# A change to a kernel

A Trainium2 kernel in raw Bass. Each change is traced through the code before it is run; then its result is given, and at the end why.

## The inputs

From the reference program:

~~~python
D_MODEL = 1024
BATCH = 1
SEQ = 256
DEPTH = 2
CTX_LEN = 256
GRID_W = 64
HEAD_DIM = 64
N_GROUPS = 4
GROUP_W = D_MODEL // N_GROUPS
MIX_W = N_GROUPS * GROUP_W
HEADS_PER_GROUP = GROUP_W // HEAD_DIM
CHUNK = 128
DIFF_D = HEAD_DIM // 2
NA_ROWS = 8
NA_COLS = 16
NA_QCOLS = 16
NA_KCOLS = 32
N_EXPERTS = 16
EXPERT_FF = D_MODEL
CAPACITY_FACTOR = 2
ROPE_BASE = 10000.0
EPS = 1e-6
DIFF_Q_BLOCK = 128
A_END = 2 * GROUP_W
B_END = A_END + GROUP_W
C_END = B_END + 3 * GROUP_W
IN_W = C_END + 3 * GROUP_W
A_HEADS = 4
A_DK = 128
A_DV = 256
A_QK = A_HEADS * A_DK
A_V = A_HEADS * A_DV
GATE_SOFT_CAP = 15.0
B_HEADS = 8
B_DK = 128
B_DV = 128
B_WIDTH = B_HEADS * B_DK
CONV_K = 4
CHUNK_2 = 64
D_FF = ((8 * D_MODEL // 3 + 255) // 256) * 256
DEEPNORM_ALPHA = (2.0 * DEPTH) ** 0.25
DEEPNORM_BETA = (8.0 * DEPTH) ** -0.25
LN_EPS = 1e-5
RMS_EPS = 1e-6
IN_SIZES = (A_QK, A_QK, A_V, A_V, A_HEADS, A_HEADS, 3 * B_WIDTH, B_WIDTH, B_HEADS, B_HEADS, D_MODEL, D_MODEL)
def setup_inputs(seed=0):
    out = dict(first_inputs(seed))
    for name, value in second_inputs(seed + 1).items():
        if name != "x":
            out[name + "_2"] = value
    return out
def setup_inputs(seed=0):
    import zlib
    import numpy as np
    out = dict(_drawn_inputs(seed))
    spreads = {}
    factors = {'norm1_g': 6.06,
     'norm2_g': 5.556,
     'head_out_g': 5.506,
     'sgu_b': 8.0,
     'diff_qn_g': 8.0,
     'diff_kn_g': 8.0,
     'diff_lambda': 3.91,
     'na_qn_g': 8.0,
     'na_kn_g': 8.0,
     'na_rpb': 8.0,
     'b_igate_2': 200.0,
     'g_mlstm_norm_2': 200.0,
     'g_gdn_norm_2': 8.0,
     'b_fgate_2': 3.101}
    for name, (base, spread) in spreads.items():
        noise = np.random.default_rng([zlib.crc32(name.encode()), seed]).standard_normal(out[name].shape)
        drawn = base * np.exp(spread * noise) if base else spread * noise
        out[name] = jnp.asarray(drawn.astype(out[name].dtype))
    for name, factor in factors.items():
        out[name] = (out[name] * factor).astype(out[name].dtype)
    return out
~~~

## The kernel

This version passes the check below. Parts that the changes do not touch are left out, as marked.

~~~python
import math
from collections import Counter
from contextlib import ExitStack, contextmanager
import concourse.bass as bass
import numpy as np
from concourse import mybir
ALU = mybir.AluOpType
ACT = mybir.ActivationFunctionType
F32 = mybir.dt.float32
AXX = mybir.AxisListType.X
P = 128
D = 1024
KT = D // P
SEQ = 256
DEPTH = 2
GRID_W = 64
HEADS = 4
HD = 64
DIFF_D = 32
NA_COLS = 16
N_EXP = 16
CAP = 2 * SEQ // N_EXP
ROPE_BASE = 10000.0
EPS = 1e-6
LN_EPS = 1e-5
IN_W = 2304
BAND = 2 * GRID_W - 1
# ... lines 28 to 33 stand in the diff
EXPERT_SLOTS = [(4, 5, 3, 0, 1, 2), (4, 5, 2, 3, 0, 1)]
PRE_CHUNKS = 19
ALL = tuple(range(BANKS))
DENSE, RULE, SIDE = (0, 1), (2, 3, 4, 5), (6, 7)
ARENA = 28632
NEG = -1e30
A_U, A_V, B_Z, C_Q, C_K, D_Q, D_K, C_V, D_V = 0, 256, 512, 768, 1024, 1280, 1536, 1792, 2048
W_A, W_B, W_CQ, W_CV, W_DQ, W_DV = 0, 512, 768, 1280, 1536, 2048
A_DK, A_DV = 128, 256
B_HEADS = 8
D_FF = 2816
FT = D_FF // P
N_IN = 9240
ALPHA = (2.0 * DEPTH) ** 0.25
W2_QA, W2_KA, W2_VA, W2_OA, W2_I, W2_F = 0, 512, 1024, 2048, 3072, 3076
W2_QKV, W2_Z, W2_BETA, W2_A, W2_GA, W2_GB = 3080, 6152, 7176, 7184, 7192, 8216
class Count:
    def __init__(self, name, eng):
        self.name, self.eng, self.per_turn = name, eng, {}
        self.base, self.local = Counter(), Counter()
        self.turn = None
        self.nth, self.taken = list(range(BANKS)), Counter()
    def due(self, what, n=1):
        self.local[what] += n
        v = self.base[what] + self.local[what]
        return v if self.turn is None else self.turn * self.per_turn[what] + v
    def unit(self, k=1, lane=ALL):
        for _ in range(k):
            b = lane[self.taken[lane] % len(lane)]
            self.taken[lane] += 1
            n = self.nth[b]
            self.nth[b] += BANKS
        return n
    def uses(self, n):
        v = n // BANKS + 1
        return v if self.turn is None else self.turn * (self.per_turn["unit"] // BANKS) + v
    @contextmanager
    def loop(self, turns, per_turn):
        self.per_turn = per_turn
        self.base.update(self.local)
        self.local = Counter()
        before = list(self.nth)
        with self.eng.Fori(0, turns) as turn:
            self.turn = turn
            yield turn
            self.turn = None
        for what, n in self.local.items():
            assert per_turn[what] == n, (self.name, what, n)
            self.base[what] += n * turns
        if self.nth != before:
            assert all(n - b == per_turn["unit"] for n, b in zip(self.nth, before)), (self.name, before, self.nth)
            self.nth = [n + per_turn["unit"] * (turns - 1) for n in self.nth]
        self.local = Counter()
def expert_turn(ns):
    turn = {"unit": 32, "chunk_used": 24, "xgc_ready": 4, "xg_used": 4, "vector_step": 8 * (ns - 1),
            "hid_silu": 8, "down_part": 8}
    turn.update({f"chunk{s}": 64 for s in range(RING)})
    return turn
def bc(ap, axis, shape):
    return ap.unsqueeze(axis).broadcast_to(shape)
def constants():
    f = np.float32
    n, c = np.arange(SEQ), np.arange(HD)
    wn = 2 * np.pi * np.outer(n, n) % (2 * np.pi * SEQ) / SEQ
    wn = 2 * np.pi * (np.outer(n, n) % SEQ) / SEQ
    wc = 2 * np.pi * (np.outer(c, c) % HD) / HD
    scale = 1.0 / math.sqrt(SEQ * HD)
    seq_dft = np.concatenate([np.cos(wn), np.sin(wn)], 1)
    two = np.eye(2)
    head_dft = np.concatenate([np.kron(two, np.cos(wc)), -np.kron(two, np.sin(wc))], 1) * scale
    half = DIFF_D // 2
    inv = (1.0 / (f(ROPE_BASE) ** (np.arange(0, half, 2, dtype=f) / f(half)))).astype(f)
    row = ((n // GRID_W).astype(f)[:, None] * inv).astype(f)
    col = ((n % GRID_W).astype(f)[:, None] * inv).astype(f)
    cos = np.concatenate([np.cos(row), np.cos(row), np.cos(col), np.cos(col)], 1)
    sin = np.concatenate([-np.sin(row), np.sin(row), -np.sin(col), np.sin(col)], 1)
    rope = np.concatenate([cos, sin], 1)
    qc = np.arange(P) % GRID_W
    kc = np.arange(SEQ) % GRID_W
    w0 = np.clip(qc - NA_COLS // 2, 0, GRID_W - NA_COLS)[:, None]
# ... lines 114 to 124 left out
    out = {
        "fold": np.concatenate([fold(64), fold(32), np.tile(np.eye(32), (4, 1))[:, 0:2]], 1),
        "seq_dft": seq_dft, "head_dft": head_dft, "rope": rope, "window": window,
        "ident": np.eye(P), "ones": np.ones((P, P)), "slots": slots, "pick": pick,
# ... lines 129 to 168 left out
def build(nc, A, out, gate_scratch, band):
    with ExitStack() as ctx:
        ring = ctx.enter_context(nc.sbuf_tensor("ring", [P, RING * KT * CN], F32))
        arena = ctx.enter_context(nc.sbuf_tensor("arena", [P, ARENA], F32))
# ... lines 173 to 186 left out
        ident, ones = view(0, 128), view(128, 4)
# ... lines 188 to 191 left out
        U = lambda n: bank[n % BANKS]
# ... lines 193 to 199 left out
        SGUT = m["sgu_t"].rearrange("p (h q) -> p h q", h=HEADS)
# ... lines 201 to 249 left out
        mm = nc.tensor.matmul
        def turn(o, i):
            k = i.shape[0]
            return nc.tensor.transpose(o, i, ident[0:k, 0:k])
# ... lines 254 to 481 left out
        def _(eng):
# ... lines 483 to 503 left out
            get(ident, A["c_ident"], "rows_in")
# ... lines 505 to 610 left out
        def bank_for(lane=ALL):
            u = pe.unit(lane=lane)
            if u >= BANKS:
                nc.tensor.wait_ge(free[u % BANKS], pe.uses(u - BANKS))
            return u
# ... lines 616 to 630 left out
        def product(o, lhs, rhs, kt, start=True, stop=True, pairs=(), singles=(), halves=()):
            for k in range(kt):
# ... lines 633 to 637 left out
                last = mm(o, lhs(k), rhs(k), start=start and k == 0, stop=stop and k == kt - 1)
# ... lines 639 to 642 left out
        def halved(us, rows, lhs, rhs, half):
            for c in range(2):
                for i in range(KT // 2):
                    k = half * (KT // 2) + i
                    g = k % 2
                    last = mm(U(us[c])[g * rows:(g + 1) * rows, :], lhs(k), rhs(i, c), start=(k < 2), stop=(k >= KT - 2))
# ... lines 649 to 665 left out
        def _(eng):
            for l in range(DEPTH):
# ... lines 668 to 676 left out
                def ada(j, lane=ALL):
                    w = slot[next_chunk(PRE_SLOTS[l])]
                    u = rows_of[j] = bank_for(lane)
                    for k in range(KT):
                        g = k % 4
                        last = mm(U(u)[32 * g:32 * g + 32, :], m["silu_c"][:, 2 * k:2 * k + 32], w[:, k, :],
# ... lines 683 to 690 left out
                def ada_fold(j, lane=ALL):
                    evacuated([rows_of[j]])
                    u = bank_for(lane)
                    for i in range(4):
                        last = mm(U(u)[:, 2 * i:2 * i + 2], ROWBUF[:, j % 2, i * P:(i + 1) * P], FOLD_ROWS,
# ... lines 696 to 715 left out
                for h in range(HEADS):
                    last = turn(U(u)[:, h * P:(h + 1) * P], SGU[:, h, :])
                last.then_inc(full[u % BANKS], 1)
                nc.tensor.wait_ge(sem["xn_ready"], pe.due("xn_ready", 4))
                ht = pe_turn_tiles(XN, 4)
                def project(w, t, at, n, singles=()):
                    u = bank_for()
                    product(U(u)[:, 0:n], lambda k: HT[:, k, t * P:(t + 1) * P], lambda k: w[:, k, at:at + n], KT,
                            singles=singles).then_inc(full[u % BANKS], 1)
                    return u
                qk, v_units = [], []
                def turn_qk(at):
                    for t in range(4):
                        nc.tensor.wait_ge(sem["qk_ready"], pe.due("qk_ready"))
                        u = bank_for()
                        for b in range(qk_from(l, t) // P, 4):
                            last = turn(U(u)[:, b * P:(b + 1) * P], PROJ[:, t, at + b * P:at + (b + 1) * P])
                        last.then_inc(full[u % BANKS], 1)
                        qk.append(u)
                for part in range(2):
                    w = slot[next_chunk(PRE_SLOTS[l])]
                    for t in range(4):
                        lo = qk_from(l, t)
                        project(w, t, lo, 512 - lo, ht if part + t == 0 else ())
                w = slot[next_chunk(PRE_SLOTS[l], 2)]
                for t in range(2):
                    v_units.append(project(w, t, 0, 512))
                turn_qk(C_Q)
                for t in range(2, 4):
                    v_units.append(project(w, t, 0, 512))
                turn_qk(D_Q)
                evacuated(qk)
                evacuated(v_units)
                todo = jobs(l)
                n = len(todo)
                def keys(t):
                    return (0, 512) if t < 2 else (SEQ, SEQ)
                def attend():
                    wt_of, score_of = {}, {}
                    def scores(i):
                        kind, t, h = todo[i]
                        k0, nk = keys(t)
                        for q in range(2 if kind == "C" else 1):
                            w = DIFF_D if kind == "C" else HD
                            r = (h % 2) * HD + q * DIFF_D
                            T = QKT[0 if kind == "C" else 1]
                            u = score_of[i] = bank_for(RULE)
                            mm(U(u)[:, 0:nk], T[r:r + w, h // 2, t * P:(t + 1) * P],
                               T[r:r + w, 2 + h // 2, k0:k0 + nk], start=True, stop=True).then_inc(full[u % BANKS], 1)
                    def turn_weights(i):
                        kind, t, h = todo[i]
                        k0, nk = keys(t)
                        if kind == "C":
                            nc.tensor.wait_ge(sem["w_diff"], pe.due("w_diff"))
                        else:
                            evacuated([score_of[i]])
                        u = wt_of[i] = bank_for(SIDE)
                        for b in range(nk // P):
                            last = turn(U(u)[:, b * P:(b + 1) * P], W[:, i % 2, b * P:(b + 1) * P])
                        last.then_inc(full[u % BANKS], 1)
                    def values(i):
                        kind, t, h = todo[i]
                        k0, nk = keys(t)
                        v = (C_V if kind == "C" else D_V) + h * HD
                        evacuated([wt_of[i]])
                        u = bank_for(SIDE)
                        for b in range(nk // P):
                            last = mm(U(u)[:, 0:HD], WT[:, i % 2, b * P:(b + 1) * P],
                                      PROJ[:, k0 // P + b, v:v + HD], start=(b == 0), stop=(b == nk // P - 1))
                        last.then_inc(full[u % BANKS], 1)
                    scores(0)
                    scores(1)
                    yield
                    for i in range(n):
                        if i + 2 < n:
                            scores(i + 2)
                        yield
                        turn_weights(i)
                        if i:
                            values(i - 1)
# ... lines 796 to 807 stand in the diff
                        turned.append(u)
                    yield
                    for c in range(2):
                        if t == 0:
                            w_out[c] = slot[next_chunk(PRE_SLOTS[l], hold=c == 1)]
                        u = bank_for(DENSE)
                        for k in range(KT):
                            if c == 0 and k % 4 == 0:
                                evacuated([turned[k // 4]])
                            last = mm(U(u)[:, :], HT[:, k, t * P:(t + 1) * P], w_out[c][:, k, :],
                                      start=(k == 0), stop=(k == KT - 1))
                            if pending[0] or (c == 1 and k == 0 and t == tiles(l)[-1]):
                                last.then_inc(sem["chunk_used"], 1)
                                pending[0] = 0
                            if k == KT - 1:
                                last.then_inc(full[u % BANKS], 1)
# ... lines 824 to 833 stand in the diff
                        turned.append(u)
                    yield
                    u = bank_for(DENSE)
                    for k in range(KT):
                        if k % 4 == 0:
                            evacuated([turned[k // 4]])
                        last = mm(U(u)[:, 0:N_EXP], HT[:, k, t * P:(t + 1) * P], RW[:, k, :], start=(k == 0), stop=(k == KT - 1))
                    last.then_inc(full[u % BANKS], 1)
                    yield
                def fill():
                    yield from ada(4, DENSE)
                    yield from ada(5, DENSE)
                    w = slot[next_chunk(PRE_SLOTS[l])]
                    b_units = []
                    for t in tiles(l):
                        ada_fold(4 + t, DENSE) if t < 2 else None
                        u = bank_for(DENSE)
                        b_units.append(u)
                        for k in range(KT):
                            last = mm(U(u)[:, 0:256], HT[:, k, t * P:(t + 1) * P], w[:, k, 0:256],
                                      start=(k == 0), stop=(k == KT - 1))
                            if pending[0]:
                                last.then_inc(sem["chunk_used"], 1)
                                pending[0] = 0
                            if k == KT - 1:
                                last.then_inc(full[u % BANKS], 1)
                            if k % 4 == 3:
                                yield
                    w = slot[next_chunk(PRE_SLOTS[l])]
                    for t in tiles(l):
                        u = bank_for(DENSE)
                        for k in range(KT):
                            last = mm(U(u)[:, :], HT[:, k, t * P:(t + 1) * P], w[:, k, :], start=(k == 0), stop=(k == KT - 1))
                            if pending[0]:
                                last.then_inc(sem["chunk_used"], 1)
                                pending[0] = 0
                            if k == KT - 1:
                                last.then_inc(full[u % BANKS], 1)
                            if k % 2:
                                yield
                        if t == 0:
                            gate_rows(0)
                    if l == 0:
                        nc.tensor.wait_ge(sem["consts"], pe.due("consts", 16 * 6))
                    evacuated(b_units)
                    first = {}
                    for s in streams(l):
                        for b in range(2):
                            u = first[s, b] = bank_for(DENSE)
                            for t in range(2):
                                last = mm(U(u)[:, :], PROJ[:, 2 * s + t, B_Z + b * P:B_Z + (b + 1) * P],
                                          SEQDFT[:, t, :], start=(t == 0), stop=(t == 1))
                            last.then_inc(full[u % BANKS], 1)
                            yield
                    for s in streams(l):
                        evacuated([first[s, 0], first[s, 1]])
                        for t in range(2):
                            u = bank_for(DENSE)
                            for b in range(2):
                                for part in range(2):
                                    last = mm(U(u)[:, b * P:(b + 1) * P],
                                              PT[:, s, b, part * SEQ + t * P:part * SEQ + (t + 1) * P],
                                              HDFT[:, part * P:(part + 1) * P], start=(part == 0), stop=(part == 1))
                                    if (s, t, b, part) == (0, 0, 0, 0):
                                        last.then_inc(sem["dft_done"], 1)
                            last.then_inc(full[u % BANKS], 1)
                            yield
                    for t in tiles(l):
                        nc.tensor.wait_ge(sem["vn_ready"], pe.due("vn_ready"))
                        u = bank_for(DENSE)
                        for h in range(HEADS):
                            last = mm(U(u)[:, h * HD:(h + 1) * HD], SGUT[:, h, :],
                                      PROJ[:, t, A_V + h * HD:A_V + (h + 1) * HD], start=True, stop=True)
                        last.then_inc(full[u % BANKS], 1)
                        yield
                    for j in range(6, 10):
                        yield from ada(j, DENSE)
                        if j > 6:
                            ada_fold(j - 1, DENSE)
                    ada_fold(9, DENSE)
# ... lines 914 to 938 left out
                def gather(s):
                    nc.tensor.wait_ge(sem["sel_ready"], pe.due("sel_ready", 2))
                    for k in range(KT):
                        u = bank_for(RULE)
                        for t in range(2):
                            last = mm(U(u)[:, :].rearrange("p (b n) -> p b n", b=4), XN[:, 2 * s + t, k * P:(k + 1) * P],
# ... lines 945 to 959 left out
                with pe.loop(4, expert_turn(ns)) as g:
                    for e in range(4):
# ... lines 962 to 971 left out
                        for c in range(2):
# ... lines 973 to 977 left out
                            for j, parts in enumerate((GATE_PARTS, UP_PARTS)):
                                for i in range(4):
                                    last = mm(U(u)[:, (4 * j + i) * M:(4 * j + i + 1) * M],
# ... lines 981 to 994 left out
                for c in range(2):
                    for t in tiles(l):
# ... lines 997 to 1000 left out
                        for b in range(4):
                            last = mm(U(u)[:, :], SELT[:, s, b, (t % 2) * P:(t % 2 + 1) * P],
# ... lines 1003 to 1006 left out
            def across(row, n):
                return ident[0:n, row:row + 1].broadcast_to([n, P])
# ... lines 1009 to 1019 left out
            def by_tokens(T, pairs, before_last):
                for c in range(2):
                    w = next_slot_2()
                    for t in range(2):
# ... lines 1024 to 1027 left out
                        if kt < KT:
                            before_last()
                            last = mm(U(u)[:, :], T[:, kt, t * P:(t + 1) * P], w[:, kt, :], start=False, stop=True)
                        last.then_inc(full[u % BANKS], 1)
            for l in range(DEPTH):
# ... lines 1033 to 1053 left out
                for r in range(16):
                    last = mm(U(u)[0:8, r // 8 * SEQ:(r // 8 + 1) * SEQ], PICK[:, 7 - r % 8:15 - r % 8], SQ[:, r, :],
# ... lines 1056 to 1066 left out
                def mlstm():
                    evacuated(qk)
                    for pair in range(2):
                        u = bank_for(SIDE)
                        for j in range(2):
                            last = mm(U(u)[:, j * SEQ:(j + 1) * SEQ], across(2 * pair + j, 4), GR[0:4, M_MAX, :],
# ... lines 1073 to 1076 left out
                    for h in range(4):
                        u = bank_for(SIDE)
                        mm(U(u)[:, 0:SEQ], KA[:, h, 0:P], QA[:, h, :], start=True, stop=True)
                        mm(U(u)[:, SEQ:SEQ + P], KA[:, h, P:SEQ], QA[:, h, P:SEQ], start=True, stop=True).then_inc(full[u % BANKS], 1)
# ... lines 1081 to 1083 left out
                    for h in range(4):
                        evacuated(scored[h:h + 1])
                        u = bank_for(SIDE)
                        mm(U(u)[:, 0:257], PA[:, h, 0:P], VA[:, 0, h, :], start=True, stop=True).then_inc(full[u % BANKS], 1)
                        u = bank_for(SIDE)
                        mm(U(u)[:, 0:257], PA[:, h, P:SEQ], VA[:, 0, h, :], start=True, stop=False)
                        mm(U(u)[:, 0:257], PA[:, h, SEQ:SEQ + P], VA[:, 1, h, :], start=False, stop=True).then_inc(full[u % BANKS], 1)
# ... lines 1091 to 1103 left out
                def dense():
                    for T in (XT2, XT2, XT2, XT2, HAT):
                        if T is HAT:
                            evacuated(ha_units)
                        for c in range(2):
                            w = next_slot_2()
                            for t in range(2):
                                u = bank_for(DENSE)
                                for quarter in range(4):
                                    for k in (2 * quarter, 2 * quarter + 1):
                                        last = mm(U(u)[:, :], T[:, k, t * P:(t + 1) * P], w[:, k, :],
# ... lines 1115 to 1121 left out
                def delta(b):
# ... lines 1123 to 1125 left out
                    def four(lhs, rhs, n=4):
                        u = bank_for(RULE)
                        for i in range(n):
                            last = mm(U(u)[:, i * P:(i + 1) * P], lhs(i), rhs(i), start=True, stop=True)
# ... lines 1130 to 1138 left out
                    for r in (R_NGK, R_GQ):
                        u = bank_for(RULE)
                        for j in range(2):
                            last = mm(U(u)[:, j * SEQ:(j + 1) * SEQ], across(hs[j], 8), GR[0:8, r, :],
# ... lines 1143 to 1176 left out
                    for i in range(4):
                        second = i % 2 == 1
                        last = mm(U(u)[:, i * P:(i + 1) * P], m.attn[:, i, :], m.u[:, i, :], start=True, stop=not second)
                        if second:
                            last = mm(U(u)[:, i * P:(i + 1) * P], m.q[:, i // 2, :], m.state[:, i // 2, :],
# ... lines 1182 to 1713 left out
        def _(eng):
# ... lines 1715 to 1727 left out
                v.reciprocal(SST[:, 0:nt], SST[:, 0:nt]).then_inc(sem["vector_step"], 1)
                nc.vector.wait_ge(sem["vector_step"], dv.due("vector_step"))
# ... lines 1730 to 1745 left out
                            add.then_inc(sem["vector_step"], 1)
                            nc.vector.wait_ge(sem["vector_step"], dv.due("vector_step"))
# ... lines 1748 to 1752 left out
                    nc.vector.wait_ge(sem["vector_step"], dv.due("vector_step"))
                u = dv.unit()
                nc.vector.wait_ge(full[u % BANKS], dv.uses(u))
                v.tensor_copy(MOD, bc(U(u)[:, 44:92], 2, [P, 48, 2])).then_inc(sem["vector_step"], 1)
                nc.vector.wait_ge(sem["vector_step"], dv.due("vector_step"))
                v.tensor_copy(COLS, U(u)[:, 0:44]).then_inc(free[u % BANKS], 1)
                nc.vector.wait_ge(free[u % BANKS], dv.uses(u))
                ts(COLS[:, 20:22], COLS[:, 20:22], 1.0 - lam_init, None, ALU.mult).then_inc(sem["vector_step"], 1)
                nc.vector.wait_ge(sem["vector_step"], dv.due("vector_step"))
# ... lines 1762 to 1774 left out
                    stt(GAIN[i], MOD[:, 24 * i + 8:24 * i + 16, :], 1.0, bc(g, 2, [P, KT, 2]), ALU.add, ALU.mult).then_inc(sem["vector_step"], 1)
                    nc.vector.wait_ge(sem["vector_step"], dv.due("vector_step"))
# ... lines 1777 to 1793 left out
                tt(SCR[:, 1400:1464].rearrange("p (a c) -> p a c", a=2), lr[:, :, 0, :], lr[:, :, 1, :], ALU.mult).then_inc(sem["vector_step"], 1)
                nc.vector.wait_ge(sem["vector_step"], dv.due("vector_step"))
# ... lines 1796 to 2123 left out
                                    ins.then_inc(sem["vector_step"], 1)
                                    nc.vector.wait_ge(sem["vector_step"], dv.due("vector_step"))
# ... lines 2126 to 2133 left out
                v.bn_stats(bn_place(t, 1), X2[:, t, CN:2 * CN]).then_inc(sem["vector_step"], 1)
                nc.vector.wait_ge(sem["vector_step"], dv.due("vector_step"))
# ... lines 2136 to 2150 left out
                            v.bn_stats(bn_place(t, 0), X2[:, t, 0:CN]).then_inc(sem["vector_step"], 1)
                            nc.vector.wait_ge(sem["vector_step"], dv.due("vector_step"))
# ... lines 2153 to 2163 left out
            for l in range(DEPTH):
# ... lines 2165 to 2308 left out
                def delta(b):
# ... lines 2310 to 2332 left out
                    step(tt(m.inv, masked(ident), m.inv, ALU.subtract))
                    step(tt(m.inv_t, m.a_t, masked(LEVEL[:, 7, :]), ALU.mult))
                    step(tt(m.inv_t, masked(ident), m.inv_t, ALU.subtract), "x0_ready")
# ... lines 2336 to 2421 left out
~~~

## The check

Each version is built for the chip and then run in the instruction-level simulator with its race detector on. The run must end, and the outputs must be finite and agree with the reference within bounds. A version can fail by a data race, a semaphore race, a deadlock, NaN or inf, wrong values, a read of memory that it has not written, or a refusal by the build. The simulator fills memory that was never written with NaN and refuses most reads of bytes that still belong to an earlier tile.

## Change 1, to the kernel above

~~~diff
--- before.py
+++ after.py
@@ -28,6 +28,7 @@
 CN = 512
 RING = 6
 BANKS = 8
+BUSY_PRODUCTS = 12
 RING_2 = 4
 SLOTS_2 = (2, 3, 0, 1)
 PRE_SLOTS = [(0, 1, 2, 3), (3, 0, 1, 2)]
@@ -796,12 +797,18 @@
                         yield
                     values(n - 1)
                 w_out = {}
+                def keep_busy(n_products):
+                    u = bank_for(DENSE)
+                    for i in range(n_products):
+                        mm(U(u)[:, 0:P], ident[:, :], ident[:, :], start=True, stop=True)
+                    return u
                 def out_tile(t):
                     yield
                     turned = []
+                    spare = keep_busy(BUSY_PRODUCTS)
                     nc.tensor.wait_ge(sem["xn_ready"], pe.due("xn_ready"))
                     for j in range(2):
-                        u = bank_for(DENSE)
+                        u = bank_for(DENSE) if j else spare
                         for k in range(4):
                             last = turn(U(u)[:, k * P:(k + 1) * P], XN[:, t, (4 * j + k) * P:(4 * j + k + 1) * P])
                         last.then_inc(full[u % BANKS], 1)
@@ -824,10 +831,11 @@
                             if k % 2:
                                 yield
                     yield
+                    spare = keep_busy(BUSY_PRODUCTS)
                     nc.tensor.wait_ge(sem["xn_ready"], pe.due("xn_ready"))
                     turned = []
                     for j in range(2):
-                        u = bank_for(DENSE)
+                        u = bank_for(DENSE) if j else spare
                         for k in range(4):
                             last = turn(U(u)[:, k * P:(k + 1) * P], XN[:, t, (4 * j + k) * P:(4 * j + k + 1) * P])
                         last.then_inc(full[u % BANKS], 1)
~~~

### Trace

1. The diff, hunk by hunk.
 - Hunk 1 adds `BUSY_PRODUCTS = 12`, a Python constant.
 - Hunk 2 adds `keep_busy(n_products)`: one `bank_for(DENSE)` and 12 matmuls `ident.T @ ident` into `U(u)[:, 0:P]`, with no increment. In `out_tile` it runs before the `xn_ready` wait, and the bank it returns replaces the j = 0 `bank_for(DENSE)`.
 - Hunk 3 does the same before the second `xn_ready` wait (the router transposes).
 - Touched: PSUM banks 0 and 1 (`DENSE = (0, 1)`), a read of `ident`, and the timing of the wait on `free[...]`. No semaphore count changes.

2. Unit numbering. Is a bank taken twice or in another order? Before, each section ran wait, `bank_for` (j=0), four transposes, `bank_for` (j=1), four transposes. After, it runs `bank_for`, 12 products, wait, four transposes on `spare`, `bank_for` (j=1). `u = bank_for(DENSE) if j else spare` evaluates `bank_for` only for j = 1, so two units are taken per section, as before. With `taken[DENSE]` even at entry, j = 0 takes bank 0 and j = 1 takes bank 1; odd swaps them. `nth` advances by 8 in each either way, and consumer numbering is untouched.

3. Generator interleaving. Could another generator take a DENSE unit between `keep_busy` and the transposes? `keep_busy` has no yield. In `out_tile` the sequence `yield`, `turned = []`, `spare = ...`, wait, loop contains no yield until after both j. In the second section `yield` comes before `spare`, and the next yield follows the loop. The order of units is unchanged.

4. Deadlock. The wait `nc.tensor.wait_ge(free[u % BANKS], pe.uses(u - BANKS))` now comes before the `xn_ready` wait. Can evacuation of the older DENSE unit depend on something TensorE issues only after this point? That older unit was already issued and given its `full` increment before this section; TensorE issues nothing between the `xn_ready` wait and the old `bank_for`, so both waits stood back to back already. Swapping two adjacent waits on monotone counters, with only self-contained products between them, blocks the same set of later instructions. `free` counts are monotone and the value is the same. For the second section, the prior units are the `w_out` products of c = 0 and c = 1, evacuated by the consumer to form the residual from which XN is made; those evacuations precede `xn_ready` in any case. For the first section, the older units come from `fill` or the previous tile, issued earlier. No cycle arises.

5. Does any evacuator read the bank while the products write it? `bank_for` waits until the previous user's `free` reached `pe.uses(u - BANKS)`. For bank 0 with u = 8m, uses(8(m-1)) = m, the m-th release. The next consumer waits for `full[bank]` at the next count, incremented only by `last.then_inc(full[u % BANKS], 1)` on the fourth transpose. The products carry no increment, so the reader cannot start early. The Trainium skill's TensorE page states that MATMULs start and complete in program order, so that increment also covers the 12 products.

6. Write over write. Products write columns 0:128 of the bank; the k = 0 transpose writes `U(u)[:, 0:128]` afterwards, on the same queue and with full partitions. Each has K = 128, so there are no different row tiles. The PSUM page's rule for row tiles does not apply, and in-order completion makes the transpose the survivor.

7. Written-bits. Each product has start=True, clearing the bank's bits, then setting columns 0:128. Does the later transpose accumulate onto ident? `turn` calls `nc.tensor.transpose(o, i, ident[0:k, 0:k])` with no flag argument visible. The existing uses place four transposes in one bank holding stale matmul data: the bank's previous DENSE unit was often a start=True product over columns 0:512, leaving bits set there. An accumulating transpose would already add onto that data in the passing version. The new state is therefore no different in kind: bits set over 0:128, clear elsewhere. The bank has no open accumulation group, since its previous unit was released. This closes.

8. Operand `ident[:, :]`. `view(0, 128)` is [128, 128] F32 in the arena; stationary 128×128, moving 128×128, output 512 bytes in one bank, F32 on both sides. Legal. Who writes it? `get(ident, A["c_ident"], "rows_in")`, long before; `turn` reads it in earlier transposes of `SGU`, `PROJ` and `W` in each layer, so the load has been waited on by TensorE. Could the arena range be rewritten at this time? The second half reads `ident` through `across` too, and the transposes just after these products read the same bytes, so its contents stay put.

9. Is the wait on `xn_ready` used to guard anything the products touch? They touch only `ident` and a released bank. The transposes, which read XN, still follow the wait. `pe.due("xn_ready")` is called the same number of times in the same order. `pending[0]` and `chunk_used` are not touched. `halved` and the expert loop are unaffected, since the `nth` totals match.

10. Name order: `keep_busy` is defined after `attend` and before `out_tile`, within the layer loop; it uses `bank_for`, `U`, `mm` and `ident`, all in scope. Its dead results are overwritten in columns 0:128 and never read.

11. Weighing. No fault is found. The riskiest access is the early write into the DENSE bank before `xn_ready`; `nc.tensor.wait_ge(free[u % BANKS], pe.uses(u - BANKS))` closes it, and the `full` increment on the last transpose holds the reader off. The forecast is that the version passes.

Verdict before the run: it passes the check (chance of passing: 95 in 100).

### Result

The version passed the check. It also gave the right result on a Trainium2 chip.

## Why change 1 passed

A near version failed with a data race:

~~~text
RaceCondition: Single-core race (core 0)
WRITE(arena) without proper synchronization with prior op READ(arena) which is PE instruction #547, but this WRITE is only synchronized with PE instructions through #535.
Prior Instruction I-1637 :  PE Matmult out=[dt.float32@bank1_set:[[512, 128], [1, 512]]] in=[dt.float32@arena_set+3002:[[28632, 128], [1, 512]], dt.float32@arena_set+3002:[[28632, 128], [1, 128]]] start_tensor_calc=True stop_tensor_calc=True tile_size=(128, 128) tile_position=(0, 0) 
[cut]
~~~

From that version to this one:

~~~diff
--- before.py
+++ after.py
@@ -29,5 +29,5 @@
 RING = 6
 BANKS = 8
-BUSY_PRODUCTS = 4
+BUSY_PRODUCTS = 12
 RING_2 = 4
 SLOTS_2 = (2, 3, 0, 1)
@@ -801,5 +801,5 @@
                     u = bank_for(DENSE)
                     for i in range(n_products):
-                        mm(U(u)[:, :], SGUT[:, 0, :], SGUT[:, :, :].rearrange("p h n -> p (h n)"), start=True, stop=True)
+                        mm(U(u)[:, 0:P], ident[:, :], ident[:, :], start=True, stop=True)
                     return u
                 def out_tile(t):
~~~

The added products carry no increment of their own, so whatever rewrites their operands must be ordered behind them by some other signal. `mm(U(u)[:, 0:P], ident[:, :], ident[:, :], start=True, stop=True)` reads only `ident`, which `view(0, 128)` places at the start of the arena. `get(ident, A["c_ident"], "rows_in")` is the only printed load. The transposes after the products, and `across` in the second half, still need those bytes.

The near version read `SGUT` instead. Its message shows an arena WRITE not ordered after the Matmult I-1637 (PE #547), which reads from `arena_set+3002` with a 512-wide moving operand and a 128-wide stationary one. That matches the old operand line. The write is synchronised with PE only through #535. Its own instruction is not printed; likely it reuses the `sgu_t` range once the last regular user of `SGUT` is done. Changing the operands removes that read. Raising 4 to 12 is not what cured it.

On the output side, `bank_for` waits on `free` before the first product, and the `full` increment stays on the fourth transpose. The TensorE skill page says MATMULs start and complete in program order, so that increment also covers the products. The race rule applied here, that this arena write must be ordered after the prior PE read of the same bytes, comes from the message.

The trace in hindsight. The forecast was right. Step 8 decided it, since operand lifetime is what separates the two versions; steps 5 and 6 close the bank side. Step 8 is thin where it matters: that `ident`'s "contents stay put" is inferred from later uses, and that TensorE waited for its load rests on left-out lines. Step 4's claim that the `w_out` evacuations "precede `xn_ready` in any case" also rests on left-out consumer code. Step 7 leans on the passing kernel's transposes into banks with bits already set. The simulator pass settles the load, deadlock and value doubts for the simulator; the correct chip run is separate evidence that the values came out right there.

To carry over. When filler matmuls without an increment are added, check who next overwrites their SBUF operands and which PE instruction that writer waits for; an operand whose bytes are kept, such as `ident`, avoids the race that a reused one, such as `SGUT`, met here.
